# A change to a kernel

A Trainium2 kernel in Tile for eight cores. Each change is traced through the code before it is run; then its result is given, and at the end why.

## The inputs

From the reference program:

~~~python
D_MODEL = 1024
BATCH = 1
SEQ = 2048
DEPTH = 1
ATTN_HEADS = 4
ATTN_HEAD_DIM = 64
ATTN_V_DIM = 2 * ATTN_HEAD_DIM
ATTN_WIDTH = ATTN_HEADS * ATTN_V_DIM
QK_COLS = ATTN_HEADS * 2 * ATTN_HEAD_DIM
Q_BLOCK = 128
CONV_CHANNELS = D_MODEL // 2
CONV_WIDTH = 31
N_BRANCHES = 2
IN_COLS = 2 * QK_COLS + ATTN_WIDTH + 2 * CONV_CHANNELS + N_BRANCHES * D_MODEL
N_GROUPS = 4
EXPERTS_PER_GROUP = 8
N_EXPERTS = N_GROUPS * EXPERTS_PER_GROUP
EXPERT_FF = D_MODEL // 2
TOP_K = 2
MOE_BLOCK = 128
PLE_DIM = 256
EPS = 1e-6
kernel_name = "hybrid_diffattn_conformer_hmoe_block"
~~~

The reference program's inputs, by name, type and shape, before any split over the cores:

~~~text
x: bfloat16 [1, 2048, 1024]
p: bfloat16 [1, 1, 2048, 256]
norm_mix: bfloat16 [1, 1024]
w_in: bfloat16 [1, 1024, 4608]
b_conv_in: bfloat16 [1, 1024]
b_gate: bfloat16 [1, 2048]
q_norm: bfloat16 [1, 2, 64]
k_norm: bfloat16 [1, 2, 64]
lambda_q1: bfloat16 [1, 64]
lambda_k1: bfloat16 [1, 64]
lambda_q2: bfloat16 [1, 64]
lambda_k2: bfloat16 [1, 64]
subln: bfloat16 [1, 128]
w_attn_out: bfloat16 [1, 512, 1024]
conv_w: bfloat16 [1, 31, 512]
conv_b: bfloat16 [1, 512]
conv_ln_g: bfloat16 [1, 512]
conv_ln_b: bfloat16 [1, 512]
w_conv_out: bfloat16 [1, 512, 1024]
b_conv_out: bfloat16 [1, 1024]
w_o: bfloat16 [1, 1024, 1024]
norm_ffn: bfloat16 [1, 1024]
w_router_group: bfloat16 [1, 1024, 4]
b_router_group: bfloat16 [1, 4]
w_router_expert: bfloat16 [1, 1024, 32]
b_router_expert: bfloat16 [1, 32]
w1: bfloat16 [1, 32, 1024, 512]
w3: bfloat16 [1, 32, 1024, 512]
w2: bfloat16 [1, 32, 512, 1024]
norm_ple: bfloat16 [1, 1024]
w_ple_gate: bfloat16 [1, 1024, 1024]
b_ple_gate: bfloat16 [1, 1024]
w_ple_proj: bfloat16 [1, 256, 1024]
~~~

## The kernel

This version passes the check below. Parts that the changes do not touch are left out, as marked.

~~~python
import contextlib
import concourse.bass as bass
import concourse.tile as tile
from concourse import mybir
BF = mybir.dt.bfloat16
F16 = mybir.dt.float16
F32 = mybir.dt.float32
I32 = mybir.dt.int32
ALU = mybir.AluOpType
AF = mybir.ActivationFunctionType
AX = mybir.AxisListType
RG = [list(range(8))]
EPS = 1e-6
BIG = 1.0e30
NBMAX = 11
NBFAST = 5
LNS = 8.317766166719343
DBG = None
def input_shard_spec():
    return {}
def kernel(tc, ins, outs):
    nc = tc.nc
    V, S, G, T, SY = nc.vector, nc.scalar, nc.gpsimd, nc.tensor, nc.sync
    st = contextlib.ExitStack()
    def dbg(name, ap):
        if DBG is not None:
            DBG(tc, name, ap)
    def pool(name, bufs=1, side=None):
        return st.enter_context(tc.sbuf_pool(name=name, bufs=bufs, side=side))
    P = pool("persist", side="left")
    small = pool("small", bufs=2, side="left")
    mm_pool = st.enter_context(tc.psum_pool(name="mm", bufs=2))
    def mm(shape, dt=F32, tag="mm"):
        return mm_pool.tile(shape, dt, name=tag, tag=tag)
# ... lines 35 to 41 left out
    ident_h = P.tile([128, 128], F16, name="ident_h")
    ident_b = P.tile([128, 128], BF, name="ident_b")
    for t_ in (ident_h, ident_b):
        G.memset(t_[:], 0.0)
        G.affine_select(out=t_[:], in_=t_[:], pattern=[[-1, 128]], compare_op=ALU.not_equal, fill=1.0, base=0, channel_multiplier=1)
    mask_q = P.tile([128, 128], BF, name="mask_q")
    G.memset(mask_q[:], 0.0)
    G.affine_select(out=mask_q[:], in_=mask_q[:], pattern=[[-1, 128]], compare_op=ALU.is_ge, fill=-BIG, base=0, channel_multiplier=1)
    mask_k = P.tile([128, 128], BF, name="mask_k")
    G.memset(mask_k[:], 0.0)
    G.affine_select(out=mask_k[:], in_=mask_k[:], pattern=[[1, 128]], compare_op=ALU.is_ge, fill=-BIG, base=0, channel_multiplier=-1)
    ones_ln = P.tile([128, 128], F16, name="ones_ln")
    G.memset(ones_ln[:], 1.0 / 512)
    ones_f = P.tile([128, 128], F16, name="ones_f")
    G.memset(ones_f[:], 1.0)
    tri = P.tile([128, 128], F16, name="tri")
    G.memset(tri[:], 0.0)
    G.affine_select(out=tri[:], in_=tri[:], pattern=[[-1, 128]], compare_op=ALU.is_ge, fill=1.0, base=0, channel_multiplier=1)
    onesrow = P.tile([1, 128], BF, name="onesrow")
    G.memset(onesrow[:], 1.0)
    iota8 = P.tile([128, 8], F32, name="iota8")
    G.iota(iota8[:], pattern=[[1, 8]], base=0, channel_multiplier=0, allow_small_or_imprecise_dtypes=True)
    iota128 = P.tile([128, 128], F16, name="iota128")
    G.iota(iota128[:], pattern=[[1, 128]], base=0, channel_multiplier=0, allow_small_or_imprecise_dtypes=True)
    tokid = P.tile([128, 8], F32, name="tokid")
    G.iota(tokid[:], pattern=[[128, 8]], base=0, channel_multiplier=1, allow_small_or_imprecise_dtypes=True)
    partb = P.tile([128, 2], F32, name="partb")
    G.iota(partb[:], pattern=[[0, 2]], base=0, channel_multiplier=1, allow_small_or_imprecise_dtypes=True)
    iota_nb = P.tile([128, NBMAX], F32, name="iota_nb")
    G.iota(iota_nb[:], pattern=[[1, NBMAX]], base=0, channel_multiplier=0, allow_small_or_imprecise_dtypes=True)
    lns = P.tile([128, 1], F32, name="lns")
    G.memset(lns[:], LNS)
    hmask = P.tile([128, 1], F32, name="hmask")
    V.tensor_scalar(out=hmask[:], in0=iota8[:, bass.ds(pid_v, 1)], scalar1=1.0, scalar2=None, op0=ALU.min)
    def rsqrt(src, n, where=None):
        where = where or small
        y = where.tile([128, n], F32, name="rsq_y", tag=f"rsq_y{n}")
        a = where.tile([128, n], F32, name="rsq_a", tag=f"rsq_a{n}")
        ti = where.tile([128, n], I32, name="rsq_i", tag=f"rsq_i{n}")
        V.tensor_scalar(out=ti[:], in0=src.bitcast(I32), scalar1=1, scalar2=None, op0=ALU.arith_shift_right)
        V.tensor_scalar(out=y[:].bitcast(I32), in0=ti[:], scalar1=-1.0, scalar2=float(0x5F3759DF), op0=ALU.mult, op1=ALU.add)
        for _ in range(2):
# ... lines 84 to 88 left out
    def mean_rstd(ss, n, inv):
        v = small.tile([128, n], F32, name="mr", tag=f"mr{n}")
        V.tensor_scalar(out=v[:], in0=ss, scalar1=inv, scalar2=EPS, op0=ALU.mult, op1=ALU.add)
        return rsqrt(v[:], n)
    def col_load(name, src, n):
        t_ = P.tile([128, n], BF, name=name + "_b")
        SY.dma_start(out=t_[:], in_=src)
        f = P.tile([128, n], F32, name=name)
        V.tensor_copy(out=f[:], in_=t_[:])
        return f
    def opened(name, bufs=1, side="right"):
        es = contextlib.ExitStack()
        return es, es.enter_context(tc.sbuf_pool(name=name, bufs=bufs, side=side))
    As, A = opened("a")
    LWs, LW = opened("lw")
    Ks, K_ = opened("kq")
    AWs, AW = opened("aw", bufs=2)
    E2s, E2 = opened("e2")
    E3s, E3 = opened("e3")
    E1s, E1 = opened("e1")
    xo = P.tile([128, 2, 1024], BF, name="xo")
    xh = E2.tile([128, 1024], BF, name="xh")
    SY.dma_start(out=xo[:], in_=x_in[0].rearrange("(b s p) d -> p s b d", b=2, p=128)[:, bass.ds(pid_sy, 1), :, :].rearrange("p s b d -> p (s b) d"))
    g_mix = col_load("g_mix", ins["norm_mix"][0].rearrange("(k p) -> p k", p=128), 8)
    SY.dma_start(out=xh[0:32, :], in_=x_in[0][bass.ds(halo_sy, 32), :])
    SY.dma_start(out=xh[32:64, :], in_=x_in[0][bass.ds(pid_sy * 128 + 992, 32), :])
    wqkv = E1.tile([128, 8, 1536], BF, name="wqkv")
# ... lines 116 to 118 left out
    w_c = LW.tile([128, 8, 1024], BF, name="w_c", tag="wbig")
    for q in range(4):
        SY.dma_start(out=w_c[:, 2 * q : 2 * q + 2, :], in_=w_in[:, 2 * q : 2 * q + 2, 1536:2560])
    KA = [K_.tile([128, 8, 128], F16, name=f"KA{b}") for b in range(2)]
    QA = [K_.tile([128, 8, 128], F16, name=f"QA{b}") for b in range(2)]
    VV = [K_.tile([128, 8, 132], F16, name=f"VV{b}") for b in range(2)]
    for b in range(2):
        G.memset(VV[b][:, :, 128:129], 1.0)
    aG = [A.tile([128, 8, 128], F16, name=f"aG{b}") for b in range(2)]
    wAll = [P.tile([128, 8, 32], F16, name=f"wAll{b}") for b in range(2)]
    tAll = [nc.dram_tensor(f"tAll{b}", [1024, 1024], F16) for b in range(2)]
    recv = [nc.dram_tensor(f"recv{b}", [1024, 1024], BF) for b in range(2)]
    yd = [nc.dram_tensor(f"yd{b}", [1024, 1024], BF) for b in range(2)]
    oAll = [nc.dram_tensor(f"oAll{b}", [1024, 1024], BF) for b in range(2)]
    CCs = contextlib.ExitStack()
    cc = CCs.enter_context(tc.collective(replica_groups=RG, shared_outs=[t_[:] for t_ in QA + KA + VV + aG + wAll] + [t_[:, :] for t_ in tAll + recv + oAll], sems=12))
    sems = list(cc.sems)
    def exchange(dst, src, acq, **pat):
        sm = sems.pop(0)
        inc = cc.remote_dma_broadcast_einops(dst, src, remote_sem=sm, **pat)
        cc.wait_inc(sm, inc, acquire=[acq])
    gqb = P.tile([128, 2, 2, 64], BF, name="gqb")
    SY.dma_start(out=gqb[:, 0], in_=ins["q_norm"][0:1].to_broadcast([128, 2, 64]))
    SY.dma_start(out=gqb[:, 1], in_=ins["k_norm"][0:1].to_broadcast([128, 2, 64]))
    gqk = P.tile([128, 2, 64], F32, name="gqk")
    V.scalar_tensor_tensor(out=gqk[:], in0=gqb[:, 0], scalar=0.125, in1=gqb[:, 1], op0=ALU.mult, op1=ALU.mult)
    uP = E2.tile([128, 2, 8, 128], F16, name="uP")
    uH = E2.tile([128, 8, 64], F16, name="uH")
    xg = E1.tile([128, 2, 2, 8, 128], F16, name="xg")
    rq = P.tile([128, 2], F32, name="rq")
    eq = P.tile([128, 2], F32, name="eq")
    gb8 = g_mix[:].unsqueeze(2)
    for b in (0, 1, 2):
        pp = 64 if b == 2 else 128
        src = xh[0:64, :] if b == 2 else xo[:, b, :]
        ss = small.tile([128, 1], F32, name="ss", tag="ss")
        if b == 2:
            V.memset(ss[:], 1.0)
        junk = small.tile([128, 1024], F16, name="junk", tag="junk", bufs=1)
        S.activation(out=junk[0:pp, :], in_=src, func=AF.Square, accum_out=ss[0:pp, :])
        ms = small.tile([128, 1], F32, name="ms", tag="ms")
        V.tensor_scalar(out=ms[:], in0=ss[:], scalar1=1.0 / 1024, scalar2=EPS, op0=ALU.mult, op1=ALU.add)
        if b < 2:
            u = E1.tile([128, 1024], F16, name="u", tag="u", bufs=2)
            r2 = small.tile([128, 2], F32, name="r2", tag="r2")
# ... lines 164 to 171 left out
            x32 = E1.tile([128, 8, 128], F32, name="x32", tag="x32")
# ... lines 173 to 181 left out
        u = E1.tile([128, 1024], F16, name="u", tag="u", bufs=2)
        V.tensor_scalar(out=u[0:pp, :], in0=src, scalar1=r[0:pp, :], scalar2=None, op0=ALU.mult)
        pt = mm([128, 8, 128], F16)
# ... lines 185 to 187 left out
        V.tensor_tensor(out=dst[:], in0=pt[:, :, 0:pp], in1=gb8.to_broadcast([128, 8, pp]), op=ALU.mult)
    for b in range(2):
        raw = E1.tile([128, 2, 8, 64], F32, name="raw", tag="raw")
        for c in (2, 0, 1):
# ... lines 192 to 198 left out
            else:
                vs = E1.tile([128, 4, 2, 128], F16, name="vs", tag="vs")
                for m in range(2):
                    S.activation(out=vs[:, :, m, :], in_=pv[:].rearrange("p (h v) -> p h v", h=4), func=AF.Copy, scale=rq[:, b : b + 1])
        sq = E1.tile([128, 16, 64], F16, name="sq", tag="sq")
        rawf = raw[:].rearrange("p c s d -> p (c s) d")
        S.activation(out=sq[:], in_=rawf, func=AF.Square, scale=0.25)
        ssq = small.tile([128, 16], F32, name="ssq", tag="ssq")
        V.tensor_reduce(out=ssq[:], in_=sq[:], axis=AX.X, op=ALU.add)
        V.tensor_scalar(out=ssq[:], in0=ssq[:], scalar1=0.25, scalar2=eq[:, b : b + 1], op0=ALU.mult, op1=ALU.add)
        rs = rsqrt(ssq[:], 16)
        V.tensor_tensor(out=rawf, in0=rawf, in1=rs[:].unsqueeze(2).to_broadcast([128, 16, 64]), op=ALU.mult)
        t1 = E1.tile([128, 8, 2, 64], F16, name="t1", tag="t1")
        t2 = E1.tile([128, 8, 2, 64], F16, name="t2", tag="t2")
        rq_ = raw[:, 0].rearrange("p (h m) d -> p h (m d)", m=2)
        V.tensor_tensor(out=rq_, in0=rq_, in1=gqk[:].rearrange("p m d -> p (m d)").unsqueeze(1).to_broadcast([128, 4, 128]), op=ALU.mult)
        V.tensor_copy(out=t1[:, :, 0, :], in_=raw[:, 0])
        S.activation(out=t1[:, :, 1, :], in_=raw[:, 1], func=AF.Copy)
        S.activation(out=t2[:, :, 0, :], in_=raw[:, 1], func=AF.Copy)
        V.tensor_tensor(out=t2[:, :, 1, :], in0=raw[:, 0], in1=t1[:, :, 0, :], op=ALU.subtract)
        V.memset(t1[:, :, 1, 0:1], 1.0)
        V.memset(t2[:, :, 1, 0:1], 0.0)
        f1 = E1.tile([128, 8, 128], F16, name="f1", tag="f1")
        f2 = E1.tile([128, 8, 128], F16, name="f2", tag="f2")
        for tsrc, f in ((t1, f1), (t2, f2)):
            pt = mm([128, 8, 128], F16, tag="acc")
            for j in range(8):
                T.transpose(pt[:, j, :], in_=tsrc[:, j].rearrange("p m d -> p (m d)"), identity=ident_h[:])
            if f is f1:
                V.tensor_copy(out=f[:], in_=pt[:])
            else:
                S.activation(out=f[:], in_=pt[:], func=AF.Copy)
        sm = sems.pop(0)
        inc = 0
        for dst, src in (
            (QA[b][0:64], f1[0:64]),
            (KA[b][64:128], f1[64:128]),
            (KA[b][0:64], f2[0:64]),
            (QA[b][64:128], f2[64:128]),
            (VV[b][:, :, 0:128], vs[:].rearrange("p h m v -> p (h m) v")),
        ):
            inc += cc.remote_dma_broadcast_einops(dst, src, remote_sem=sm, rearrange="R p S f -> S p R f")
        cc.wait_inc(sm, inc, acquire=[QA[b][:], KA[b][:], VV[b][:]])
    E1s.close()
    MWs, MW = opened("mw", side="left")
    W1 = MW.tile([128, 32, 512], BF, name="W1")
    subg = col_load("subg", ins["subln"][0].rearrange("(d o) -> d o", o=1), 1)
    V.tensor_scalar(out=subg[:], in0=subg[:], scalar1=0.8, scalar2=None, op0=ALU.mult)
    lamv = P.tile([128, 4, 64], BF, name="lamv")
    for j, n in enumerate(("lambda_q1", "lambda_k1", "lambda_q2", "lambda_k2")):
        SY.dma_start(out=lamv[:, j, :], in_=ins[n][0:1, :].to_broadcast([128, 64]))
    lprod = P.tile([128, 2, 64], F32, name="lprod")
    V.tensor_tensor(out=lprod[:], in0=lamv[:, 0::2, :], in1=lamv[:, 1::2, :], op=ALU.mult)
    lsum = P.tile([128, 2], F32, name="lsum")
    V.tensor_reduce(out=lsum[:], in_=lprod[:], axis=AX.X, op=ALU.add)
    S.activation(out=lsum[:], in_=lsum[:], func=AF.Exp)
    nlam = P.tile([128, 1], F32, name="nlam")
    V.tensor_tensor(out=nlam[:], in0=lsum[:, 1:2], in1=lsum[:, 0:1], op=ALU.subtract)
    V.tensor_scalar(out=nlam[:], in0=nlam[:], scalar1=-0.2, scalar2=None, op0=ALU.add)
    m65 = [P.tile([128, 4, 65], F16, name=f"m65_{j}") for j in range(4)]
    for j in range(4):
        G.memset(m65[j][:], 0.0)
    aS = [AW.tile([128, 8, 128], F16, name=f"aS{b}", bufs=1) for b in range(2)]
    def keys(j, n):
        return KA[j // 8][:, j % 8 : j % 8 + n, :]
    def attn_max(b, g):
        mt = m65[2 * b + g]
        mx = AW.tile([128, 4, 4], F32, name="mx", tag="mx")
        for e in range(4):
            i = 4 * g + e
            chunks = [(4 * c, min(4, 8 * b + i + 1 - 4 * c)) for c in range((8 * b + i + 4) // 4)]
            for ch, (j, nb) in enumerate(chunks):
                n = nb * 128
                last = ch == len(chunks) - 1
                ps = mm([128, 512], tag="s1")
                T.matmul(ps[:, 0:n], lhsT=QA[b][:, i, :], rhs=keys(j, nb), start=True, stop=not last)
                if last:
                    T.matmul(ps[:, n - 128 : n], lhsT=ident_b[:], rhs=mask_q[:], start=False, stop=True)
                V.tensor_reduce(out=mx[:, e, ch : ch + 1], in_=ps[:, 0:n], axis=AX.X, op=ALU.max)
            V.tensor_reduce(out=mt[:, e, 64:65], in_=mx[:, e, 0 : len(chunks)], axis=AX.X, op=ALU.max, negate=True)
        pm = mm([128, 4, 128], F16, tag="s1")
        for e in range(4):
            T.transpose(pm[0:65, e, :], in_=mt[:, e, :], identity=ident_h[:])
        V.tensor_copy(out=QA[b][64:65, 4 * g : 4 * g + 4, :], in_=pm[64:65])
    def attn_out(b, g):
        acc = [mm([128, 2, 132], tag="acc") for _ in range(2)]
        for kb in range(8 * b + 4 * g + 4):
            e0 = max(0, kb - 8 * b - 4 * g)
            n = (4 - e0) * 128
            diag = kb >= 8 * b + 4 * g
            p2 = mm([128, 512], tag="s2")
            T.matmul(p2[:, 0:n], lhsT=keys(kb, 1), rhs=QA[b][:, 4 * g + e0 : 4 * g + 4, :], start=True, stop=not diag)
            if diag:
                T.matmul(p2[:, 0:128], lhsT=ident_b[:], rhs=mask_k[:], start=False, stop=True)
            pT = AW.tile([128, 512], F16, name="pT", tag="pT", bufs=3)
            S.activation(out=pT[:, 0:n], in_=p2[:, 0:n], func=AF.Exp, bias=lns[:])
            for e in range(e0, 4):
                T.matmul(acc[e // 2][:, e % 2, 0:129], lhsT=pT[:, (e - e0) * 128 : (e - e0 + 1) * 128], rhs=VV[kb // 8][:, kb % 8, 0:129], start=(kb == 0 and e % 2 == 0), stop=(kb == 8 * b + 4 * g + e), skip_group_check=True)
        for a in range(2):
            rl = AW.tile([128, 2, 1], F32, name="rl", tag="rl")
            V.reciprocal(out=rl[:], in_=acc[a][:, :, 128:129])
            V.tensor_tensor(out=aS[b][:, 4 * g + 2 * a : 4 * g + 2 * a + 2, :], in0=acc[a][:, :, 0:128], in1=rl[:].to_broadcast([128, 2, 128]), op=ALU.mult)
    def attention(b):
        attn_out(b, 0)
        attn_out(b, 1)
        exchange(aG[b][:], aS[b][:], aG[b][:], rearrange="R p S f -> S p R f")
    aTs = {}
    def row_pre(b):
        aGv = aG[b][:].rearrange("p (h m) v -> p h m v", m=2)
        ad = AW.tile([128, 4, 128], F32, name="ad", tag="ad", bufs=1)
        V.scalar_tensor_tensor(out=ad[:], in0=aGv[:, :, 1, :], scalar=nlam[:], in1=aGv[:, :, 0, :], op0=ALU.mult, op1=ALU.add)
        asq = AW.tile([128, 4, 128], F32, name="asq", tag="asq", bufs=1)
        S.activation(out=asq[:], in_=ad[:], func=AF.Square)
        s4 = AW.tile([128, 4], F32, name="s4", tag="s4")
        V.tensor_reduce(out=s4[:], in_=asq[:], axis=AX.X, op=ALU.add)
        r4 = mean_rstd(s4[:], 4, 1.0 / 128)
        ah = AW.tile([128, 4, 128], F16, name="ah", tag="ah", bufs=1)
        V.tensor_tensor(out=ah[:], in0=ad[:], in1=r4[:].unsqueeze(2).to_broadcast([128, 4, 128]), op=ALU.mult)
        pt = mm([128, 4, 128], F16, tag="acc")
        for k in range(4):
            T.transpose(pt[:, k, :], in_=ah[:, k, :], identity=ident_h[:])
        aT = A.tile([128, 4, 128], F16, name=f"aT{b}")
        V.tensor_scalar(out=aT[:], in0=pt[:], scalar1=subg[:], scalar2=None, op0=ALU.mult)
        aTs[b] = aT
    attn_max(0, 0)
    attn_max(0, 1)
    attention(0)
    row_pre(0)
    attn_max(1, 0)
    attn_max(1, 1)
    cw = E2.tile([31, 512], BF, name="cw")
    SY.dma_start(out=cw[:], in_=ins["conv_w"][0])
    cwT = E2.tile([128, 4, 31], F32, name="cwT")
    for ct in range(4):
        pt = mm([128, 32], BF)
        T.transpose(pt[:, 0:31], in_=cw[:, ct * 128 : (ct + 1) * 128], identity=ident_b[0:31, 0:31])
        V.tensor_copy(out=cwT[:, ct, :], in_=pt[:, 0:31])
    bci = col_load("bci", ins["b_conv_in"][0].rearrange("(k p) -> p k", p=128), 8)
    V.tensor_scalar(out=bci[:, 4:8], in0=bci[:, 4:8], scalar1=0.5, scalar2=None, op0=ALU.mult)
# ... lines 338 to 340 left out
    V.tensor_scalar(out=clg[:], in0=clg[:], scalar1=0.5, scalar2=None, op0=ALU.mult)
    V.tensor_scalar(out=clb[:], in0=clb[:], scalar1=0.5, scalar2=None, op0=ALU.mult)
    bco = col_load("bco", ins["b_conv_out"][0].rearrange("(k p) -> p k", p=128), 8)
    bg = col_load("bg", ins["b_gate"][0].rearrange("(k p) -> p k", p=128), 16)
    V.tensor_scalar(out=bg[:], in0=bg[:], scalar1=0.5, scalar2=None, op0=ALU.mult)
    cT = E2.tile([128, 4, 2, 160], F16, name="cT")
    for ct in range(4):
        pa = mm([128, 2, 160])
        pg = mm([128, 2, 160])
        for ps, c0 in ((pg, 512 + ct * 128), (pa, ct * 128)):
            for k in range(8):
# ... lines 352 to 354 left out
        th = E3.tile([128, 2, 160], F32, name="th", tag="th", bufs=2)
        S.activation(out=th[:], in_=pg[:], func=AF.Tanh, scale=0.5, bias=bci[:, 4 + ct : 5 + ct])
        V.tensor_scalar(out=th[:], in0=th[:], scalar1=0.5, scalar2=0.5, op0=ALU.mult, op1=ALU.add)
        V.scalar_tensor_tensor(out=cT[:, ct], in0=pa[:], scalar=bci[:, ct : ct + 1], in1=th[:], op0=ALU.add, op1=ALU.mult)
    V.tensor_scalar(out=cT[:, :, 0, 0:32], in0=cT[:, :, 0, 0:32], scalar1=hmask[:], scalar2=None, op0=ALU.mult)
    E4s, E4 = opened("e4")
    cv = E4.tile([128, 2, 4, 256], F16, name="cv")
    for ct in range(4):
        pc = mm([128, 256])
        for j0, nj in ((0, 8), (8, 8), (16, 8), (24, 7)):
            dg = E2.tile([128, 8, 128], BF, name="dg", tag="dg", bufs=5)
            (V if (j0 // 8) % 2 else G).tensor_tensor(
                out=dg[:, 0:nj, :],
                in0=ident_b[:].unsqueeze(1).to_broadcast([128, nj, 128]),
                in1=cwT[:, ct, j0 : j0 + nj].unsqueeze(2).to_broadcast([128, nj, 128]),
                op=ALU.mult,
            )
            for j in range(j0, j0 + nj):
                T.matmul(pc[:], lhsT=dg[:, j - j0, :], rhs=cT[:, ct, :, 2 + j : 130 + j], start=(j == 0), stop=(j == 30))
        S.activation(out=cv[:, 0, ct, :], in_=pc[:], func=AF.Identity, bias=cvb[:, ct : ct + 1])
        V.tensor_tensor(out=cv[:, 1, ct, :], in0=cv[:, 0, ct, :], in1=cv[:, 0, ct, :], op=ALU.mult)
    pst = mm([128, 2, 256])
    for ct in range(4):
        T.matmul(pst[:, 0, :], lhsT=ones_ln[:], rhs=cv[:, 0, ct, :], start=(ct == 0), stop=(ct == 3))
    for ct in range(4):
        T.matmul(pst[:, 1, :], lhsT=ones_ln[:], rhs=cv[:, 1, ct, :], start=(ct == 0), stop=(ct == 3))
    mu = E4.tile([128, 2, 256], F32, name="mu")
    V.tensor_copy(out=mu[:], in_=pst[:])
    var = E4.tile([128, 256], F32, name="var")
    V.tensor_tensor(out=var[:], in0=mu[:, 0, :], in1=mu[:, 0, :], op=ALU.mult)
    V.tensor_tensor(out=var[:], in0=mu[:, 1, :], in1=var[:], op=ALU.subtract)
    V.tensor_scalar(out=var[:], in0=var[:], scalar1=0.0, scalar2=EPS, op0=ALU.max, op1=ALU.add)
    rv_ = rsqrt(var[:], 256, E4)
    xn = E4.tile([128, 4, 256], F32, name="xn")
    V.tensor_tensor(out=xn[:], in0=cv[:, 0], in1=mu[:, 0, :].unsqueeze(1).to_broadcast([128, 4, 256]), op=ALU.subtract)
    V.tensor_tensor(out=xn[:], in0=xn[:], in1=rv_[:].unsqueeze(1).to_broadcast([128, 4, 256]), op=ALU.mult)
    c2 = cv[:, 0]
    for ct in range(4):
        th = E4.tile([128, 256], F32, name="th2", tag="th2", bufs=2)
        V.tensor_scalar(out=xn[:, ct, :], in0=xn[:, ct, :], scalar1=clg[:, ct : ct + 1], scalar2=clb[:, ct : ct + 1], op0=ALU.mult, op1=ALU.add)
        S.activation(out=th[:], in_=xn[:, ct, :], func=AF.Tanh)
        V.scalar_tensor_tensor(out=c2[:, ct, :], in0=th[:], scalar=1.0, in1=xn[:, ct, :], op0=ALU.add, op1=ALU.mult)
    dbg("c2", c2)
    w_co = E2.tile([128, 4, 1024], BF, name="w_co")
    gta = A.tile([128, 8, 256], F16, name="gta")
    gtb = E2.tile([128, 8, 256], F16, name="gtb")
    for gc in range(8):
        wg = E3.tile([128, 8, 256], BF, name="wg", tag="wg", bufs=4)
        SY.dma_start(out=wg[:], in_=w_in[:, :, 2560 + gc * 256 : 2816 + gc * 256])
        for j in range(2):
            pg = mm([128, 256])
            for k in range(8):
                T.matmul(pg[:], lhsT=wg[:, k, j * 128 : (j + 1) * 128], rhs=uP[:, :, k, :], start=(k == 0), stop=(k == 7))
            i = gc * 2 + j
            S.activation(out=(gta if i < 8 else gtb)[:, i % 8, :], in_=pg[:], func=AF.Tanh, scale=0.5, bias=bg[:, i : i + 1])
    SY.dma_start(out=w_co[:], in_=ins["w_conv_out"][0].rearrange("(k p) n -> p k n", p=128))
    for g_ in (gta, gtb):
        V.tensor_scalar(out=g_[:], in0=g_[:], scalar1=1.0, scalar2=None, op0=ALU.add)
    w_ao = LW.tile([128, 4, 1024], BF, name="w_ao", tag="wmid")
    w_o = LW.tile([128, 8, 1024], BF, name="w_o", tag="wbig")
    SY.dma_start(out=w_ao[:], in_=ins["w_attn_out"][0].rearrange("(k p) n -> p k n", p=128))
    SY.dma_start(out=w_o[:], in_=ins["w_o"][0].rearrange("(k p) n -> p k n", p=128))
    def expert_load(dst, name, n):
        for e in range(4):
            pid_e = SY.snap(pid_sy + 8 * e)
            SY.dma_start(out=dst[:, e * n : e * n + n, :], in_=ins[name][0].rearrange("e (k p) n -> p e k n", p=128)[:, bass.ds(pid_e, 1)].rearrange("p e k n -> p (e k) n"))
    expert_load(W1, "w1", 8)
    zt = E2.tile([128, 1024], BF, name="zt")
# ... lines 423 to 426 left out
    mb = A.tile([128, 8, 256], F16, name="mb")
# ... lines 428 to 436 left out
    W3 = MW2.tile([128, 32, 512], BF, name="W3")
    W2 = MW2.tile([128, 16, 1024], BF, name="W2")
    expert_load(W3, "w3", 8)
    expert_load(W2, "w2", 4)
    Rs, R_ = opened("route", side="left")
    def bcast_load(name, src):
        t_ = P.tile([128, 1024], BF, name=name)
        SY.dma_start(out=t_[:], in_=src.to_broadcast([128, 1024]))
        return t_
    gffn = bcast_load("gffn", ins["norm_ffn"][0:1, :])
    gple = bcast_load("gple", ins["norm_ple"][0:1, :])
    wr = P.tile([128, 8, 36], BF, name="wr")
    SY.dma_start(out=wr[:, :, 0:4], in_=ins["w_router_group"][0].rearrange("(k p) n -> p k n", p=128))
    SY.dma_start(out=wr[:, :, 4:36], in_=ins["w_router_expert"][0].rearrange("(k p) n -> p k n", p=128))
    br = P.tile([1, 36], BF, name="br")
    SY.dma_start(out=br[:, 0:4], in_=ins["b_router_group"][0:1, :])
    SY.dma_start(out=br[:, 4:36], in_=ins["b_router_expert"][0:1, :])
    def norm_row(src, gain, dst):
        ss = small.tile([128, 1], F32, name="ss2", tag="ss")
        junk = small.tile([128, 1024], F16, name="junk2", tag="junk", bufs=1)
        S.activation(out=junk[:], in_=src, func=AF.Square, accum_out=ss[:])
        r = mean_rstd(ss[:], 1, 1.0 / 1024)
        V.scalar_tensor_tensor(out=dst, in0=src, scalar=r[:], in1=gain[:], op0=ALU.mult, op1=ALU.mult)
    def row_T(src, dst):
        pt = mm([128, 8, 128], F16)
        for k in range(8):
            T.transpose(pt[:, k, :], in_=src[:, k * 128 : (k + 1) * 128], identity=ident_h[:])
        V.tensor_copy(out=dst, in_=pt[:])
    def rt(shape, name, dt=F32):
        return R_.tile(shape, dt, name=name, tag=name)
    def route_half(bsel):
        bb = slice(bsel, bsel + 1)
        gl = L[:, bb, 0:4]
# ... lines 470 to 514 left out
    h = P.tile([128, 2, 1024], F32, name="h")
    L = P.tile([128, 2, 36], F32, name="L")
    w32 = P.tile([128, 2, 4, 8], F16, name="w32")
    rid = P.tile([128, 2, 2], I32, name="rid")
    def row_stage(b, RW):
        bs = slice(b * 128, (b + 1) * 128)
        aT = aTs[b]
        mT = RW.tile([128, 8, 128], F16, name="mT", tag="mT")
        for q in range(2):
            pa = mm([128, 4, 128])
            for d in range(4):
                for k in range(4):
                    T.matmul(pa[:, d, :], lhsT=w_ao[:, k, (4 * q + d) * 128 : (4 * q + d + 1) * 128], rhs=aT[:, k, :], start=(k == 0), stop=(k == 3))
            ma = RW.tile([128, 4, 128], F32, name="ma", tag="ma")
            V.tensor_tensor(out=ma[:], in0=pa[:], in1=gta[:, 4 * q : 4 * q + 4, bs], op=ALU.mult)
            V.tensor_tensor(out=mT[:, 4 * q : 4 * q + 4, :], in0=ma[:], in1=mb[:, 4 * q : 4 * q + 4, bs], op=ALU.add)
        for n in range(2):
            ph = mm([128, 512])
            for k in range(8):
                T.matmul(ph[:], lhsT=mT[:, k, :], rhs=w_o[:, k, n * 512 : (n + 1) * 512], start=(k == 0), stop=(k == 7))
            V.scalar_tensor_tensor(out=h[:, b, n * 512 : (n + 1) * 512], in0=ph[:], scalar=0.5, in1=xo[:, b, n * 512 : (n + 1) * 512], op0=ALU.mult, op1=ALU.add)
        tt = RW.tile([128, 1024], F16, name="tt", tag="tt")
        norm_row(h[:, b, :], gffn, tt[:])
        exchange(tAll[b][:, :].rearrange("(r p) d -> p r d", r=8), tt[:], tAll[b][:, :], repeat="R p d -> S p R d")
        tT = RW.tile([128, 8, 128], F16, name="tT", tag="tT")
        row_T(tt, tT[:])
        pl = mm([128, 36])
        for k in range(8):
            T.matmul(pl[:], lhsT=tT[:, k, :], rhs=wr[:, k, :], start=(k == 0), stop=False)
        T.matmul(pl[:], lhsT=onesrow[:], rhs=br[:], start=False, stop=True)
        V.tensor_copy(out=L[:, b, :], in_=pl[:])
        route_half(b)
        exchange(wAll[b][:], w32[:, b].rearrange("p g e -> p (g e)"), wAll[b][:], repeat="R p f -> S p R f")
    def index(b):
# ... lines 549 to 606 left out
        wsl = P.tile([128, NBMAX], F32, name=f"wsl{b}")
        V.tensor_copy(out=wsl[:], in_=pidx[:, 1, :])
        gidx = P.tile([128, NBMAX], I32, name=f"gidx{b}")
# ... lines 610 to 613 left out
        sidx = P.tile([128, NBMAX], I32, name=f"sidx{b}")
# ... lines 615 to 619 left out
        ctl = P.tile([128, NBMAX + 1], I32, name=f"ctl{b}")
        V.tensor_copy(out=ctl[:, 0:NBMAX], in_=egs[:])
        V.tensor_copy(out=ctl[:, NBMAX : NBMAX + 1], in_=eblk[:, 3:4])
        return gidx, wsl, sidx, ctl
    RW0s, RW0 = opened("rw0")
    row_stage(0, RW0)
    RW0s.close()
    ix0 = index(0)
    attention(1)
    row_pre(1)
    AWs.close()
    Ks.close()
    MPs, MP = opened("mp", bufs=2)
# ... lines 633 to 637 left out
    def gather(b, j, ix, tag="xs", bufs=3):
        xs = MP.tile([128, 1024], F16, name="xs", tag=tag, bufs=bufs)
        G.indirect_dma_start(out=xs[:], out_offset=None, in_=tAll[b][:, :], in_offset=bass.IndirectOffsetOnAxis(ap=ix[0][:, j : j + 1], axis=0))
        return xs
    def block(b, j, xs, ix):
        _, wsl, sidx, ctl = ix
        ev = T.value_load(ctl[0:1, j : j + 1], min_val=0, max_val=3)
        xT = MP.tile([128, 8, 128], F16, name="xT", tag="xT")
        pt = mm([128, 8, 128], F16, tag="acc")
        for k in range(8):
            T.transpose(pt[:, k, :], in_=xs[:, k * 128 : (k + 1) * 128], identity=ident_h[:])
        V.tensor_copy(out=xT[:], in_=pt[:])
        pa = mm([128, 512], tag="s1")
        for k in range(8):
            T.matmul(pa[:], lhsT=xT[:, k, :], rhs=W1[:, bass.ds(ev * 8 + k, 1), :], start=(k == 0), stop=(k == 7))
        pb = mm([128, 512], tag="s1")
        for k in range(8):
            T.matmul(pb[:], lhsT=xT[:, k, :], rhs=W3[:, bass.ds(ev * 8 + k, 1), :], start=(k == 0), stop=(k == 7))
        sa = MP.tile([128, 512], F16, name="sa", tag="sa")
        S.activation(out=sa[:], in_=pa[:], func=AF.Silu)
        hd = MP.tile([128, 512], F16, name="hd", tag="hd")
        V.tensor_tensor(out=hd[:], in0=pb[:], in1=sa[:], op=ALU.mult)
        ph = mm([128, 4, 128], F16, tag="acc")
        for k in range(4):
            T.transpose(ph[:, k, :], in_=hd[:, k * 128 : (k + 1) * 128], identity=ident_h[:])
        hT = MP.tile([128, 4, 128], F16, name="hT", tag="hT")
        V.tensor_copy(out=hT[:], in_=ph[:])
        ys = MP.tile([128, 1024], BF, name="ys", tag="ys")
        for n in range(2):
            py = mm([128, 512], tag="s2")
            for k in range(4):
                T.matmul(py[:], lhsT=hT[:, k, :], rhs=W2[:, bass.ds(ev * 4 + k, 1), n * 512 : (n + 1) * 512], start=(k == 0), stop=(k == 3))
            S.activation(out=ys[:, n * 512 : (n + 1) * 512], in_=py[:], func=AF.Copy, scale=wsl[:, j : j + 1])
        G.indirect_dma_start(out=yd[b][:, :], out_offset=bass.IndirectOffsetOnAxis(ap=sidx[:, j : j + 1], axis=0), in_=ys[:], in_offset=None, bounds_check=1023, oob_is_err=False)
    def overflow(b, ix, nbt):
        with tc.If(nbt > NBFAST):
            for j in range(NBFAST, NBMAX):
                block(b, j, gather(b, j, ix, "xs_f", 1), ix)
        exchange(recv[b][:, :].rearrange("(R a) d -> R a d", R=8), yd[b][:, :].rearrange("(S a) d -> S a d", S=8), recv[b][:, :], rearrange="R S a d -> S R a d")
    def ple(b, PL2):
        yg = PL2.tile([128, 2, 1024], BF, name="yg", tag="yg")
        for c in range(2):
            G.indirect_dma_start(out=yg[:, c, :], out_offset=None, in_=recv[b][:, :], in_offset=bass.IndirectOffsetOnAxis(ap=rid[:, b, c : c + 1], axis=0))
        for c in range(2):
            V.tensor_tensor(out=h[:, b, :], in0=h[:, b, :], in1=yg[:, c, :], op=ALU.add)
        hn = MP.tile([128, 1024], F16, name="hn", tag="xs_f", bufs=1)
        norm_row(h[:, b, :], gple, hn[:])
        hnT = PL2.tile([128, 8, 128], F16, name="hnT", tag="hnT")
        row_T(hn, hnT[:])
        ob = PL2.tile([128, 1024], BF, name="ob", tag="ob")
        for n in range(2):
            ns = slice(n * 512, (n + 1) * 512)
            pz = mm([128, 512])
            T.matmul(pz[:], lhsT=onesrow[:], rhs=bpg[:, ns], start=True, stop=False)
            for k in range(8):
                T.matmul(pz[:], lhsT=hnT[:, k, :], rhs=wpg[:, k, ns], start=False, stop=(k == 7))
            gz = PL2.tile([128, 512], F32, name="gz", tag="gz")
            S.activation(out=gz[:], in_=pz[:], func=AF.Tanh, scale=0.5)
            V.tensor_scalar(out=gz[:], in0=gz[:], scalar1=0.5, scalar2=0.5, op0=ALU.mult, op1=ALU.add)
            V.tensor_tensor(out=gz[:], in0=gz[:], in1=pp[:, b, ns], op=ALU.mult)
            V.tensor_tensor(out=ob[:, ns], in0=gz[:], in1=h[:, b, ns], op=ALU.add)
        exchange(oAll[b][:, :].rearrange("(r p) d -> p r d", r=8), ob[:], oAll[b][:, :], repeat="R p d -> S p R d")
        for q in range(4):
            (SY if q % 2 == 0 else S).dma_start(out=outs[0][0][b * 1024 + q * 256 : b * 1024 + q * 256 + 256, :], in_=oAll[b][q * 256 : q * 256 + 256, :])
# ... lines 702 to 707 left out
    for n, (b, j) in enumerate(todo):
# ... lines 709 to 712 left out
        if (b, j) == (1, 0):
            overflow(0, ix0, nbts[0])
            wpg = LW.tile([128, 8, 1024], BF, name="wpg", tag="wbig")
            V.tensor_copy(out=wpg[:, 0, 0:1], in_=wAll[1][:, 0, 0:1])
            SY.dma_start(out=wpg[:], in_=ins["w_ple_gate"][0].rearrange("(k p) n -> p k n", p=128))
            wpp = LW.tile([128, 4, 1024], BF, name="wpp", tag="wmid")
            V.tensor_copy(out=wpp[:, 0, 0:1], in_=wAll[1][:, 0, 0:1])
            SY.dma_start(out=wpp[:, 0:2, :], in_=ins["w_ple_proj"][0].rearrange("(k p) n -> p k n", p=128))
            PL1s, PL1 = opened("ple1")
            bpg = PL1.tile([1, 1024], BF, name="bpg")
            SY.dma_start(out=bpg[:], in_=ins["b_ple_gate"][0:1, :])
            pown = PL1.tile([128, 2, 256], BF, name="pown")
            SY.dma_start(out=pown[:], in_=ins["p"][0, 0].rearrange("(b s p) d -> p s b d", b=2, p=128)[:, bass.ds(pid_sy, 1)].rearrange("p s b d -> p (s b) d"))
            pT_ = PL1.tile([128, 2, 256], BF, name="pT_")
            for k in range(2):
# ... lines 728 to 731 left out
            pp = PL1.tile([128, 2, 1024], BF, name="pp")
            for b in range(2):
                for n in range(2):
                    pq = mm([128, 512])
                    for k in range(2):
                        T.matmul(pq[:], lhsT=pT_[:, k, b * 128 : (b + 1) * 128], rhs=wpp[:, k, n * 512 : (n + 1) * 512], start=(k == 0), stop=(k == 1))
                    S.activation(out=pp[:, b, n * 512 : (n + 1) * 512], in_=pq[:], func=AF.Copy)
            PL2s, PL2 = opened("ple2")
        if (b, j) == (1, 3):
            ple(0, PL2)
    overflow(1, ix1, nbts[1])
    ple(1, PL2)
    CCs.close()
    dbg("h2", h[:])
    PL2s.close()
    PL1s.close()
    MPs.close()
    LWs.close()
    As.close()
    Rs.close()
    MW2s.close()
    MWs.close()
    st.close()
~~~

## The check

Each version is built for the chip and then run in the instruction-level simulator with its race detector on. The run must end, and the outputs must be finite and agree with the reference within bounds. A version can fail by a data race, a semaphore race, a deadlock, NaN or inf, wrong values, a read of memory that it has not written, or a refusal by the build. The simulator fills memory that was never written with NaN and refuses most reads of bytes that still belong to an earlier tile. Tile gives a tile its slot at its first write; tiles of one tag take their slots in the order in which the code first writes them, while other ready work may be reordered; a deadlock over slots is found when the kernel is built.

## Change 1, to the kernel above

~~~diff
--- before.py
+++ after.py
@@ -129,9 +129,8 @@
     tAll = [nc.dram_tensor(f"tAll{b}", [1024, 1024], F16) for b in range(2)]
     recv = [nc.dram_tensor(f"recv{b}", [1024, 1024], BF) for b in range(2)]
     yd = [nc.dram_tensor(f"yd{b}", [1024, 1024], BF) for b in range(2)]
-    oAll = [nc.dram_tensor(f"oAll{b}", [1024, 1024], BF) for b in range(2)]
     CCs = contextlib.ExitStack()
-    cc = CCs.enter_context(tc.collective(replica_groups=RG, shared_outs=[t_[:] for t_ in QA + KA + VV + aG + wAll] + [t_[:, :] for t_ in tAll + recv + oAll], sems=12))
+    cc = CCs.enter_context(tc.collective(replica_groups=RG, shared_outs=[t_[:] for t_ in QA + KA + VV + aG + wAll] + [t_[:, :] for t_ in tAll + recv], sems=12))
     sems = list(cc.sems)
     def exchange(dst, src, acq, **pat):
         sm = sems.pop(0)
@@ -255,7 +254,7 @@
     nlam = P.tile([128, 1], F32, name="nlam")
     V.tensor_tensor(out=nlam[:], in0=lsum[:, 1:2], in1=lsum[:, 0:1], op=ALU.subtract)
     V.tensor_scalar(out=nlam[:], in0=nlam[:], scalar1=-0.2, scalar2=None, op0=ALU.add)
-    m65 = [P.tile([128, 4, 65], F16, name=f"m65_{j}") for j in range(4)]
+    m65 = [AW.tile([128, 4, 65], F16, name=f"m65_{j}", bufs=1) for j in range(4)]
     for j in range(4):
         G.memset(m65[j][:], 0.0)
     aS = [AW.tile([128, 8, 128], F16, name=f"aS{b}", bufs=1) for b in range(2)]
@@ -343,6 +342,17 @@
     bco = col_load("bco", ins["b_conv_out"][0].rearrange("(k p) -> p k", p=128), 8)
     bg = col_load("bg", ins["b_gate"][0].rearrange("(k p) -> p k", p=128), 16)
     V.tensor_scalar(out=bg[:], in0=bg[:], scalar1=0.5, scalar2=None, op0=ALU.mult)
+    sel = E2.tile([128, 32], F16, name="sel")
+    with nc.allow_low_precision("sums of zeros and a one"):
+        V.tensor_reduce(out=sel[:], in_=ident_h[:].rearrange("p (c m) -> p m c", m=32), axis=AX.X, op=ALU.add)
+    dg = E2.tile([128, 4, 31, 32], BF, name="dg")
+    for ct in range(4):
+        (V if ct % 2 else G).tensor_tensor(
+            out=dg[:, ct],
+            in0=sel[:].unsqueeze(1).to_broadcast([128, 31, 32]),
+            in1=cwT[:, ct, :].unsqueeze(2).to_broadcast([128, 31, 32]),
+            op=ALU.mult,
+        )
     cT = E2.tile([128, 4, 2, 160], F16, name="cT")
     for ct in range(4):
         pa = mm([128, 2, 160])
@@ -360,17 +370,24 @@
     E4s, E4 = opened("e4")
     cv = E4.tile([128, 2, 4, 256], F16, name="cv")
     for ct in range(4):
+        pus = [mm([128, 2, 256]) for _ in range(2)]
+        for j in range(31):
+            c = 32 * (j % 4)
+            for q in range(4):
+                T.matmul(
+                    pus[q // 2][c : c + 32, q % 2, :],
+                    lhsT=dg[32 * q : 32 * q + 32, ct, j, :],
+                    rhs=cT[32 * q : 32 * q + 32, ct, :, 2 + j : 130 + j],
+                    start=(j < 4 and q % 2 == 0),
+                    stop=(j >= 27),
+                    skip_group_check=True,
+                )
+        part = E4.tile([128, 4, 256], F16, name="part", tag="part", bufs=2)
+        V.tensor_copy(out=part[:, 0:2, :], in_=pus[0][:])
+        S.activation(out=part[:, 2:4, :], in_=pus[1][:], func=AF.Copy)
         pc = mm([128, 256])
-        for j0, nj in ((0, 8), (8, 8), (16, 8), (24, 7)):
-            dg = E2.tile([128, 8, 128], BF, name="dg", tag="dg", bufs=5)
-            (V if (j0 // 8) % 2 else G).tensor_tensor(
-                out=dg[:, 0:nj, :],
-                in0=ident_b[:].unsqueeze(1).to_broadcast([128, nj, 128]),
-                in1=cwT[:, ct, j0 : j0 + nj].unsqueeze(2).to_broadcast([128, nj, 128]),
-                op=ALU.mult,
-            )
-            for j in range(j0, j0 + nj):
-                T.matmul(pc[:], lhsT=dg[:, j - j0, :], rhs=cT[:, ct, :, 2 + j : 130 + j], start=(j == 0), stop=(j == 30))
+        for q in range(4):
+            T.matmul(pc[32 * q : 32 * q + 32, :], lhsT=sel[:], rhs=part[:, q, :], start=True, stop=True, skip_group_check=True)
         S.activation(out=cv[:, 0, ct, :], in_=pc[:], func=AF.Identity, bias=cvb[:, ct : ct + 1])
         V.tensor_tensor(out=cv[:, 1, ct, :], in0=cv[:, 0, ct, :], in1=cv[:, 0, ct, :], op=ALU.mult)
     pst = mm([128, 2, 256])
@@ -437,7 +454,6 @@
     W3 = MW2.tile([128, 32, 512], BF, name="W3")
     W2 = MW2.tile([128, 16, 1024], BF, name="W2")
     expert_load(W3, "w3", 8)
-    expert_load(W2, "w2", 4)
     Rs, R_ = opened("route", side="left")
     def bcast_load(name, src):
         t_ = P.tile([128, 1024], BF, name=name)
@@ -624,6 +640,9 @@
     RW0s, RW0 = opened("rw0")
     row_stage(0, RW0)
     RW0s.close()
+    for e in range(4):
+        V.tensor_copy(out=W2[:, 4 * e, 0:1], in_=w32[:, 0, 0, 0:1])
+    expert_load(W2, "w2", 4)
     ix0 = index(0)
     attention(1)
     row_pre(1)
@@ -639,7 +658,7 @@
         xs = MP.tile([128, 1024], F16, name="xs", tag=tag, bufs=bufs)
         G.indirect_dma_start(out=xs[:], out_offset=None, in_=tAll[b][:, :], in_offset=bass.IndirectOffsetOnAxis(ap=ix[0][:, j : j + 1], axis=0))
         return xs
-    def block(b, j, xs, ix):
+    def block(b, j, xs, ix, ytag="ys", ybufs=2):
         _, wsl, sidx, ctl = ix
         ev = T.value_load(ctl[0:1, j : j + 1], min_val=0, max_val=3)
         xT = MP.tile([128, 8, 128], F16, name="xT", tag="xT")
@@ -662,7 +681,7 @@
             T.transpose(ph[:, k, :], in_=hd[:, k * 128 : (k + 1) * 128], identity=ident_h[:])
         hT = MP.tile([128, 4, 128], F16, name="hT", tag="hT")
         V.tensor_copy(out=hT[:], in_=ph[:])
-        ys = MP.tile([128, 1024], BF, name="ys", tag="ys")
+        ys = MP.tile([128, 1024], BF, name="ys", tag=ytag, bufs=ybufs)
         for n in range(2):
             py = mm([128, 512], tag="s2")
             for k in range(4):
@@ -672,33 +691,38 @@
     def overflow(b, ix, nbt):
         with tc.If(nbt > NBFAST):
             for j in range(NBFAST, NBMAX):
-                block(b, j, gather(b, j, ix, "xs_f", 1), ix)
+                block(b, j, gather(b, j, ix, "xs_f", 1), ix, "ys_f", 1)
         exchange(recv[b][:, :].rearrange("(R a) d -> R a d", R=8), yd[b][:, :].rearrange("(S a) d -> S a d", S=8), recv[b][:, :], rearrange="R S a d -> S R a d")
-    def ple(b, PL2):
+    def ple_gather(b, PL2):
         yg = PL2.tile([128, 2, 1024], BF, name="yg", tag="yg")
         for c in range(2):
             G.indirect_dma_start(out=yg[:, c, :], out_offset=None, in_=recv[b][:, :], in_offset=bass.IndirectOffsetOnAxis(ap=rid[:, b, c : c + 1], axis=0))
+        return yg
+    def ple(b, yg, ob, PL2):
+        ss = small.tile([128, 2], F32, name="ss3", tag="ss3")
+        junk = small.tile([128, 1024], F16, name="junk3", tag="junk", bufs=1)
+        hn = MP.tile([128, 1024], BF, name="hn", tag="xs_f", bufs=1)
         for c in range(2):
             V.tensor_tensor(out=h[:, b, :], in0=h[:, b, :], in1=yg[:, c, :], op=ALU.add)
-        hn = MP.tile([128, 1024], F16, name="hn", tag="xs_f", bufs=1)
-        norm_row(h[:, b, :], gple, hn[:])
-        hnT = PL2.tile([128, 8, 128], F16, name="hnT", tag="hnT")
-        row_T(hn, hnT[:])
-        ob = PL2.tile([128, 1024], BF, name="ob", tag="ob")
+        V.tensor_tensor(out=hn[:], in0=h[:, b, :], in1=gple[:], op=ALU.mult)
+        S.activation(out=junk[:], in_=h[:, b, :], func=AF.Square, accum_out=ss[:, 0:1])
+        hnT = PL2.tile([128, 8, 128], BF, name="hnT", tag="hnT")
+        pt = mm([128, 8, 128], BF)
+        for k in range(8):
+            T.transpose(pt[:, k, :], in_=hn[:, k * 128 : (k + 1) * 128], identity=ident_b[:])
+        S.activation(out=hnT[:, 0:4, :], in_=pt[:, 0:4, :], func=AF.Copy)
+        V.tensor_copy(out=hnT[:, 4:8, :], in_=pt[:, 4:8, :])
+        r = mean_rstd(ss[:, 0:1], 1, 1.0 / 1024)
         for n in range(2):
             ns = slice(n * 512, (n + 1) * 512)
             pz = mm([128, 512])
-            T.matmul(pz[:], lhsT=onesrow[:], rhs=bpg[:, ns], start=True, stop=False)
             for k in range(8):
-                T.matmul(pz[:], lhsT=hnT[:, k, :], rhs=wpg[:, k, ns], start=False, stop=(k == 7))
+                T.matmul(pz[:], lhsT=hnT[:, k, :], rhs=wpg[:, k, ns], start=(k == 0), stop=(k == 7))
             gz = PL2.tile([128, 512], F32, name="gz", tag="gz")
-            S.activation(out=gz[:], in_=pz[:], func=AF.Tanh, scale=0.5)
-            V.tensor_scalar(out=gz[:], in0=gz[:], scalar1=0.5, scalar2=0.5, op0=ALU.mult, op1=ALU.add)
-            V.tensor_tensor(out=gz[:], in0=gz[:], in1=pp[:, b, ns], op=ALU.mult)
+            V.scalar_tensor_tensor(out=gz[:], in0=pz[:], scalar=r[:], in1=bpg[:, ns], op0=ALU.mult, op1=ALU.add)
+            S.activation(out=gz[:], in_=gz[:], func=AF.Tanh, scale=0.5)
+            V.scalar_tensor_tensor(out=gz[:], in0=gz[:], scalar=1.0, in1=pp[:, b, ns], op0=ALU.add, op1=ALU.mult)
             V.tensor_tensor(out=ob[:, ns], in0=gz[:], in1=h[:, b, ns], op=ALU.add)
-        exchange(oAll[b][:, :].rearrange("(r p) d -> p r d", r=8), ob[:], oAll[b][:, :], repeat="R p d -> S p R d")
-        for q in range(4):
-            (SY if q % 2 == 0 else S).dma_start(out=outs[0][0][b * 1024 + q * 256 : b * 1024 + q * 256 + 256, :], in_=oAll[b][q * 256 : q * 256 + 256, :])
     ix1 = index(1)
     ixs = (ix0, ix1)
     todo = [(b, j) for b in range(2) for j in range(NBFAST)]
@@ -719,8 +743,8 @@
             V.tensor_copy(out=wpp[:, 0, 0:1], in_=wAll[1][:, 0, 0:1])
             SY.dma_start(out=wpp[:, 0:2, :], in_=ins["w_ple_proj"][0].rearrange("(k p) n -> p k n", p=128))
             PL1s, PL1 = opened("ple1")
-            bpg = PL1.tile([1, 1024], BF, name="bpg")
-            SY.dma_start(out=bpg[:], in_=ins["b_ple_gate"][0:1, :])
+            bpg = PL1.tile([128, 1024], BF, name="bpg")
+            SY.dma_start(out=bpg[:], in_=ins["b_ple_gate"][0:1, :].to_broadcast([128, 1024]))
             pown = PL1.tile([128, 2, 256], BF, name="pown")
             SY.dma_start(out=pown[:], in_=ins["p"][0, 0].rearrange("(b s p) d -> p s b d", b=2, p=128)[:, bass.ds(pid_sy, 1)].rearrange("p s b d -> p (s b) d"))
             pT_ = PL1.tile([128, 2, 256], BF, name="pT_")
@@ -735,20 +759,35 @@
                     pq = mm([128, 512])
                     for k in range(2):
                         T.matmul(pq[:], lhsT=pT_[:, k, b * 128 : (b + 1) * 128], rhs=wpp[:, k, n * 512 : (n + 1) * 512], start=(k == 0), stop=(k == 1))
-                    S.activation(out=pp[:, b, n * 512 : (n + 1) * 512], in_=pq[:], func=AF.Copy)
+                    S.activation(out=pp[:, b, n * 512 : (n + 1) * 512], in_=pq[:], func=AF.Copy, scale=0.5)
             PL2s, PL2 = opened("ple2")
         if (b, j) == (1, 3):
-            ple(0, PL2)
+            ob0 = PL2.tile([128, 1024], BF, name="ob0")
+            ple(0, ple_gather(0, PL2), ob0, PL2)
     overflow(1, ix1, nbts[1])
-    ple(1, PL2)
     CCs.close()
+    Rs.close()
+    MW2s.close()
+    MWs.close()
+    OGs, OG = opened("og", side="left")
+    og = OG.tile([128, 2, 8, 1024], BF, name="og")
+    with tc.collective(replica_groups=RG, shared_outs=[og[:]], sems=2) as cc2:
+        def send(b, ob):
+            sm = cc2.sems[b]
+            inc = cc2.remote_dma_broadcast_einops(og[:, b], ob[:], remote_sem=sm, repeat="R p f -> S p R f")
+            cc2.wait_inc(sm, inc, acquire=[og[:, b]])
+            for q in range(4):
+                (SY if q % 2 == 0 else S).dma_start(out=outs[0][0][b * 1024 + q * 256 : b * 1024 + q * 256 + 256, :].rearrange("(r p) d -> p r d", p=128), in_=og[:, b, 2 * q : 2 * q + 2, :])
+        yg1 = ple_gather(1, PL2)
+        send(0, ob0)
+        ob1 = MP.tile([128, 1024], BF, name="ob1", tag="ys_f", bufs=1)
+        ple(1, yg1, ob1, PL2)
+        send(1, ob1)
     dbg("h2", h[:])
     PL2s.close()
     PL1s.close()
     MPs.close()
     LWs.close()
     As.close()
-    Rs.close()
-    MW2s.close()
-    MWs.close()
+    OGs.close()
     st.close()
~~~

### Trace

1. Inventory in diff order.
 - `oAll` is dropped from DRAM and from `shared_outs`; `sems=12` stays.
 - `m65` moves from `P` to `AW`, four names with `bufs=1`.
 - New `sel` [128,32] F16 and `dg` [128,4,31,32] BF in `E2`; the old five-slot `dg` goes.
 - The conv loop uses two `mm` banks `pus`, a `part` tile (2 slots, `E4`), and `pc`.
 - The `W2` load moves after `row_stage(0)`, behind four small copies.
 - `block` takes `ytag`/`ybufs`; overflow uses `ys_f`, one slot.
 - `ple` splits into `ple_gather` and `ple`; normalization moves after the matmul; `hn`/`hnT` become BF.
 - `bpg` becomes [128,1024]; `pp` is scaled by 0.5.
 - The tail closes the left pools, opens `og`, and enters a second collective with two semaphores.

2. Semaphores. `sems.pop(0)` runs twice in the QKV loop, twice in `attention`, four times in `row_stage` (`tAll`, `wAll`, two halves) and twice in `overflow`: 10 of 12. The two `oAll` exchanges are gone; `cc2.sems[0]` and `cc2.sems[1]` each serve one send and one wait. No popped semaphore serves two waits.

3. `m65` lifetime. `G.memset(m65[j][:], 0.0)` writes all of each tile. The last readers are the transposes in `attn_max(1, 1)`, and `AWs.close()` comes after `row_pre(1)`. Each name has its own slot. The size is 520 B each, 2080 B moved from left to right.

4. `sel` and `dg` values. The view `"p (c m) -> p m c"` sums four identity columns 32c+m, so `sel[p,m]` is 1 exactly when p mod 32 = m. The F16 reduction is inside `nc.allow_low_precision`. `dg[p,ct,j,m]` = sel·cwT[p,ct,j]; `cwT` was filled in its own loop above. GpSimd reads only SBUF here. `E2` drops 10240 B of `dg` and gains 7936 + 64; `part` adds 4096 in `E4`, a small net growth whose total cannot be formed.

5. Conv addressing, ct=0. At j=0, c=0: q=0 takes rows 0–31 and writes `pus[0][0:32, 0, :]`; q=1 takes rows 32–63 and writes `pus[0][0:32, 1, :]`; q=2 and q=3 do likewise in `pus[1]`. At j=17, c=32. At j=30, c=64. Each matmul has K=32, M=32, N=256. `pus[i]` is 2·256·4 = 2048 B, exactly one bank.

6. Do the start flags clear live sums? `start=(j < 4 and q % 2 == 0)`: at j=0, q=0 clears bank 0 × quadrant 0, both halves; q=1 finds its bits clear and overwrites. For j=1, 2, 3 the quadrant is new. From j=4 everything accumulates. The last writes per quadrant are j=27 (c=96), 28, 29, 30, which match `stop=(j >= 27)`. Every partition of both banks is written before `part` is copied. The accumulation flags are sound if writes land one at a time.

7. Do they land one at a time? q=0 and q=1 are adjacent on TensorE. Their stationary operands start at partitions 0 and 32, so they are different row tiles; both outputs are in the same bank and the same quadrant 0. The Trainium skill's TensorE page says matmuls whose row groups differ run concurrently, starting about 4 ns apart. At N=256 each streams over 100 ns, so their writes overlap.

8. What might separate them? There is no engine change and no semaphore; only Tile's TensorE queue order holds, and that is not enough across row tiles. The Trainium skill's PSUM page says that different row tiles may not access one PSUM bank at the same time, that software must keep them apart, and that one bank × quadrant written by two row tiles of one tiling mode raises the collision error from 4 columns up. Disjoint columns (`q % 2` = 0 or 1) do not help, since the collision goes by bank × quadrant. The same occurs for q=2 and q=3 in `pus[1]`, at every j and ct: 31·2 pairs per ct. This is a PSUM bank conflict between unordered writes.

9. Rest of the conv. `pc[32q:32q+32]` uses `lhsT=sel[:]` with K=128, so one row span and four column tiles; the start flags clear disjoint quadrants. Row 32a+m of `part[:, q]` is summed over a into 32q+m, the right channel. `pc` is the third `mm` tile in two slots and waits for `part[:, 0:2, :]` to be read, which waits on nothing later. No cycle.

10. `W2`. The copies read `w32[:, 0, 0, 0:1]`, which the `wAll` exchange in `row_stage(0)` also needs written; `route_half` itself is partly left out. The DMAs then cover chunks 4e to 4e+3 completely, ordered as write after write, before any `block`.

11. `ys_f` and `xs_f`. First writes follow code order: overflow(0), `hn` of `ple(0)`, overflow(1), `hn` of `ple(1)`, and `ob1` after overflow(1) for `ys_f`. Each holder's last reader precedes the next holder in code.

12. `ple` arithmetic. tanh(0.5·(r·(h·g)W + b)) + 1, times 0.5·pp, equals the old sigmoid times pp. `ss[:, 1:2]` is never read. `scalar_tensor_tensor` has a single PSUM input. The split evacuation of `pt` puts ScalarE and VectorE on one bank; Tile tracks same-bank pairs of different engines and serializes them.

13. Tail. `og` is 2·8·1024·2 = 32768 B, as large as `W1` whose left space is freed. Rows b·1024 + r·128 + p match `"(r p) d -> p r d"` with r = 2q, 2q+1. Could a peer write `og` while `W1` is still in use here? The left pools close before `OG` opens and `og` is declared in `shared_outs`; the collective's ready handshake would have to cover the release, and its code is not printed, so no verdict rests on it. `yg1` reuses the slot of `yg` after the additions of `ple(0)`.

14. Forecast. Addressing, flags, lifetimes and arithmetic hold on the printed lines. The one fault that follows is step 8: adjacent matmuls from different row tiles, concurrent in the array, write one bank and quadrant with nothing between them, on every schedule. It is met in the conv stage, before `W2`, `ple` or `og` matter. The expected failure is a bank conflict reported as a race, with the remaining doubt on whether the simulator models overlap inside TensorE.

Verdict before the run: it fails with a data race (chance of passing: 36 in 100).

### Result

The version failed with a data race.

~~~text
concourse.bass_interp.WorkerRaceCondition: Worker process crashed during simulation: 1 (exit code 1), 2 (exit code 1), 3 (exit code 1), 4 (exit code 1), 5 (exit code 1), 6 (exit code 1), 7 (exit code 1), 8 (exit code 1)
Worker 1 raised bass_rust.PsumBankConflict: PSUM bank conflict (core 0): PE WRITE(mm_1129) and the earlier PE WRITE(mm_1129) both use PSUM bank 0, partitions 0-31, and nothing orders them: the earlier instruction is PE instruction #596 and engine PE is only synchronized with PE instructions through #584. PSUM collision: two Tensor Engine matmuls from different row tiles (stationary operands at SBUF partitions 0 and 32, tiling mode 32x32) write the same PSUM bank quadrant (partitions 0-31 and 0-31) without ordering. The PE array runs different row tiles of one tiling mode concurrently; on trn2  [cut]
Prior Instruction I-1131 :  PE Matmult out=[dt.float32@mm_1129_set:[[512, 32], [1, 256]]] in=[dt.float16@cT_971_set+2:[[1280, 32], [160, 2], [1, 128]], dt.bfloat16@dg_966_set:[[3968, 32], [1, 32]]] start_tensor_calc=True stop_tensor_calc=False tile_size=(32, 32) tile_position=(0, 0) ldweights=False  layer=timed_kernel
Current Instruction I-1132 :  PE Matmult out=[dt.float32@mm_1129_set+256:[[512, 32], [1, 256]]] in=[dt.float16@cT_971_set+40962:[[1280, 32], [160, 2], [1, 128]], dt.bfloat16@dg_966_set+126976:[[3968, 32], [1, 32]]] start_tensor_calc=False stop_tensor_calc=False tile_size=(32, 32) tile_position=(32, 0) ldweights=False  layer=timed_kernel
Prior Instruction Traceback:
File "kernel.py", line 377, in kernel
T.matmul(
Current Instruction Traceback:
File "kernel.py", line 377, in kernel
T.matmu
~~~

## Trying a fix

Steps 7 and 8 found this. I-1131 and I-1132 are q=0 and q=1 at ct=0, j=0: stationary operands at partitions 0 and 32, columns 0 and 256 of `mm_1129`, bank 0, partitions 0-31. Each row tile needs its own bank; tags "s1" and "s2" lend four. The message is cut after "on trn2".

~~~diff
--- before.py
+++ after.py
@@ -371,19 +371,20 @@
     cv = E4.tile([128, 2, 4, 256], F16, name="cv")
     for ct in range(4):
-        pus = [mm([128, 2, 256]) for _ in range(2)]
+        pus = [mm([128, 256], tag=t_) for t_ in ("s1", "s1", "s2", "s2")]
         for j in range(31):
             c = 32 * (j % 4)
             for q in range(4):
                 T.matmul(
-                    pus[q // 2][c : c + 32, q % 2, :],
+                    pus[q][c : c + 32, :],
                     lhsT=dg[32 * q : 32 * q + 32, ct, j, :],
                     rhs=cT[32 * q : 32 * q + 32, ct, :, 2 + j : 130 + j],
-                    start=(j < 4 and q % 2 == 0),
+                    start=(j < 4),
                     stop=(j >= 27),
                     skip_group_check=True,
                 )
         part = E4.tile([128, 4, 256], F16, name="part", tag="part", bufs=2)
-        V.tensor_copy(out=part[:, 0:2, :], in_=pus[0][:])
-        S.activation(out=part[:, 2:4, :], in_=pus[1][:], func=AF.Copy)
+        for q in range(2):
+            V.tensor_copy(out=part[:, q, :], in_=pus[q][:])
+            S.activation(out=part[:, 2 + q, :], in_=pus[2 + q][:], func=AF.Copy)
         pc = mm([128, 256])
         for q in range(4):
~~~

Each q keeps one bank through all 31 taps, and its four column tiles write separate quadrants, so `start=(j < 4)` clears each once. The next ct reuses a bank only after its copy. The four tags already hold two banks each, so PSUM does not grow, and "s1" and "s2" hold no tile across the conv that waits for it. The remaining risk is a fault hidden later, chiefly the handover of `W1` space to `og`, or rounding in `part` and `hn`. Chance of passing: 77 in 100.

The patched version passed the check.

The run confirms that the conflict is gone, with values in bounds and no second fault in the printed check; it was not run on a chip. The patch cures the fault: each row tile has its own bank. "Each row tile needs its own bank" above is stricter than the rule, which asks only that two row tiles of one tiling mode do not write one bank × quadrant with nothing ordering them. It gives up two copies per ct for four, half-filled banks, and independence from the attention tiles of tags "s1" and "s2", whose slots the conv now shares. The printed matmuls show no other place to mend.

## Why change 1 failed

The deciding rule is in the Trainium skill's PSUM page and the message: different row tiles of one tiling mode run concurrently and may not write one bank × quadrant at the same time, even in disjoint columns; Tile gives two TensorE writes queue order only. Before the change each conv matmul spanned all 128 rows, so there was one row tile. A chip would be expected to fail too: that page gives error 1004 at 4 or more columns, and here there are 256. This kernel on a chip: not run.

The trace in hindsight. Steps 7 and 8 decided it. Step 14's doubt "whether the simulator models overlap inside TensorE" is settled as far as the check needs: its message takes different row tiles of one tiling mode as concurrent and refuses their unordered writes.

Step 9 is false in "waits for `part[:, 0:2, :]` to be read": a slot frees when `pus[0][:]` or `pus[1][:]` has been read by the copy that writes its half of `part`; `part` itself is read by the matmuls into `pc`.

Steps 10 and 13 rested partly on left-out lines (`route_half`, the side of `MW2`) and on the ready handshake, whose code is not printed. The patched version keeps those lines and passed, so no second fault showed there.

To carry over. When a matmul is split into 32-row pieces, check that pieces with operands at different start partitions never write the same PSUM bank and quadrant with nothing ordering them; disjoint columns and queue order do not protect them.
